# A change to a kernel

A Trainium2 kernel in Tile for eight cores. Each change is traced through the code before it is run; then its result is given, and at the end why.

## The inputs

From the reference program:

~~~python
D_MODEL = 1024
BATCH = 1
SEQ = 512
DEPTH = 1
PLE_DIM = 256
CONV_CH = 512
CONV_WIDTH = 31
ATTN_HEADS = 4
ATTN_HD = 64
ATTN_VD = 2 * ATTN_HD
ATTN_QK = ATTN_HEADS * 2 * ATTN_HD
ATTN_W = ATTN_HEADS * ATTN_VD
POOL_CH = 512
POOL_WINDOWS = (2, 4, 8, 16)
POOL_GROUPS = 4
POOL_GC = POOL_CH // POOL_GROUPS
N_BRANCH = 3
D_FF = 4 * D_MODEL
REL_BUCKETS = 32
REL_MAX_DIST = 128
Q_BLOCK = 128
EPS = 1e-6
IN_SPLITS = (CONV_CH, CONV_CH, ATTN_QK, ATTN_QK, ATTN_W, POOL_CH, N_BRANCH * D_MODEL)
D_IN = CONV_CH * 2 + ATTN_QK * 2 + ATTN_W + POOL_CH + N_BRANCH * D_MODEL
kernel_name = "hybrid_gated_conv_diffattn_pool_block"
_drawn_inputs = setup_float32
def setup_float32(seed: int = 0) -> dict:
    key = jax.random.key(0)
    ks = jax.random.split(key, 32)
    f32 = jnp.float32
    def nrm(k, shape, fan_in):
        return jax.random.normal(k, shape, f32) * (fan_in ** -0.5)
    def gain(k, shape):
        return 1.0 + 0.05 * jax.random.normal(k, shape, f32)
    def small(k, shape):
        return 0.02 * jax.random.normal(k, shape, f32)
    L = DEPTH
    return {
        "x": jax.random.normal(ks[0], (BATCH, SEQ, D_MODEL), f32),
        "p": jax.random.normal(ks[1], (DEPTH, BATCH, SEQ, PLE_DIM), f32),
        "rel_bias": 0.5 * jax.random.normal(ks[2], (REL_BUCKETS, ATTN_HEADS), f32),
        "g_pre_mix": gain(ks[3], (L, D_MODEL)),
        "w_in": nrm(ks[4], (L, D_MODEL, D_IN), D_MODEL),
        "conv_dw_w": nrm(ks[5], (L, CONV_WIDTH, 1, CONV_CH), CONV_WIDTH),
        "conv_dw_b": small(ks[6], (L, CONV_CH)),
        "conv_ln_g": gain(ks[7], (L, CONV_CH)),
        "conv_ln_b": small(ks[8], (L, CONV_CH)),
        "w_conv_out": nrm(ks[9], (L, CONV_CH, D_MODEL), CONV_CH),
        "lam_p": 0.1 * jax.random.normal(ks[10], (L, 4, ATTN_HD), f32),
        "subln_g": gain(ks[11], (L, ATTN_VD)),
        "w_attn_out": nrm(ks[12], (L, ATTN_W, D_MODEL), ATTN_W),
        "pool_w": nrm(ks[13], (L, POOL_GROUPS, POOL_GC, POOL_GC), POOL_GC),
        "pool_scale": gain(ks[14], (L, POOL_CH)),
        "w_pool_out": nrm(ks[15], (L, POOL_CH, D_MODEL), POOL_CH),
        "w_out": nrm(ks[16], (L, D_MODEL, D_MODEL), D_MODEL),
        "g_post_mix": gain(ks[17], (L, D_MODEL)),
        "g_pre_mlp": gain(ks[18], (L, D_MODEL)),
        "w_mlp_in": nrm(ks[19], (L, D_MODEL, D_FF), D_MODEL),
        "w_mlp_out": nrm(ks[20], (L, D_FF, D_MODEL), D_FF),
        "g_post_mlp": gain(ks[21], (L, D_MODEL)),
        "w_ple_proj": nrm(ks[22], (L, PLE_DIM, D_MODEL), PLE_DIM),
        "w_ple_gate": nrm(ks[23], (L, D_MODEL, D_MODEL), D_MODEL),
    }
def setup_float32(seed=0):
    import zlib
    import numpy as np
    out = dict(_drawn_inputs(seed))
    spreads = {}
    factors = {'conv_dw_b': 3.995, 'conv_ln_g': 2.897, 'conv_ln_b': 8.0}
    for name, (base, spread) in spreads.items():
        noise = np.random.default_rng([zlib.crc32(name.encode()), seed]).standard_normal(out[name].shape)
        drawn = base * np.exp(spread * noise) if base else spread * noise
        out[name] = __import__('jax').numpy.asarray(drawn.astype(out[name].dtype))
    for name, factor in factors.items():
        out[name] = (out[name] * factor).astype(out[name].dtype)
    return out
def setup_inputs():
    return {k: jnp.asarray(v).astype(jnp.bfloat16) for k, v in setup_float32(0).items()}
~~~

## The kernel

This version passes the check below.

~~~python
import ml_dtypes
import numpy as np
import concourse.tile as tile
from concourse import bass, mybir
from concourse.libnrt import PhysicalAddress, get_dma_mask_from_physical
from concourse.replica_groups import logical_to_physical_core_id
BF = mybir.dt.bfloat16
F = mybir.dt.float32
A = mybir.AluOpType
AF = mybir.ActivationFunctionType
AX = mybir.AxisListType
S = 512
D = 1024
EPS = 1e-6
ALL = ("core_a", "core_b", "hbm")
OFF_CA, OFF_CB, OFF_Q, OFF_K, OFF_V, OFF_PU, OFF_GL = 0, 512, 1024, 1536, 2048, 2560, 3072
def input_shard_spec():
    return {
        "x": (None, ALL, None),
        "p": (None, None, ALL, None),
        "rel_bias": (None, ("core_a", "core_b")),
        "pool_scale": (None, ("core_a", "core_b")),
        "conv_dw_w": (None, None, None, ALL),
        "conv_dw_b": (None, ALL),
        "w_mlp_in": (None, None, ALL),
        "w_mlp_out": (None, ALL, None),
    }
def _bucket(n):
    if n < 16:
        return n
    v = np.float32(np.log(np.float32(n) / np.float32(16))) / np.float32(np.log(128 / 16)) * np.float32(16)
    return min(16 + int(v), 31)
def _constants():
    bf = ml_dtypes.bfloat16
    a = np.zeros((128, 704), np.float32)
    a[:, 0:128] = np.eye(128)
    for p in range(128):
        a[p, 128 + p // 2 * 2] = 1.0
        a[p, 129 + p // 2 * 2] = 1.0
        a[p, 256 + p % 64] = 0.5
    for i in range(384):
        d = 255 - i
        if d >= 0:
            a[_bucket(d), 320 + i] += 1.0
            a[31, 320 + i] -= 1.0
        else:
            a[32, 320 + i] = -1e30
    c = np.zeros((128, 384), np.float32)
    c[:, 0:128] = np.eye(128)[::-1]
    for p in range(128):
        c[p, 128 + p % 64] = 1.0
        c[p, 256 + 64 + p % 64] = 1.0
    bands = np.zeros((8, 128, 272), np.float32)
    for core in range(8):
        w = 2 ** (core // 2 + 1)
        for t in range(128):
            for tp in range(max(0, t - w + 1), t + 1):
                bands[core, tp, t] = 1.0 / w
                bands[core, tp, 144 + t] = 1.0 / min(t + 1, w)
            bands[core, t, t] -= 1.0
            bands[core, t, 144 + t] -= 1.0
        for t in range(16):
            for tp in range(128):
                if tp >= 128 + t - w + 1:
                    bands[core, tp, 128 + t] = 1.0 / w
    return a.astype(bf), c.astype(bf), bands.astype(bf)
def kernel(tc, ins, outs):
    nc = tc.nc
    V, SC, PE, GP, SY = nc.vector, nc.scalar, nc.tensor, nc.gpsimd, nc.sync
    out = outs[0]
    groups = [list(range(8))]
    a_np, c_np, bands_np = _constants()
    a_dr = nc.inline_tensor(a_np, name="csta")
    c_dr = nc.inline_tensor(c_np, name="cstb")
    bands_dr = nc.inline_tensor(bands_np, name="bands")
    hank = nc.dram_tensor("hankel", [1, 384], BF, kind="Internal")
    sync_dep = mybir.DependencyInfo(mybir.DependencyClass.Sync, mybir.DependencyReason.DATA)
    with tc.sbuf_pool(name="sb", bufs=1) as sb, tc.psum_pool(name="ps", bufs=8) as ps:
        def bank(nm, dt=F):
            return ps.tile([128, 512 if dt == F else 1024], dt, name=nm, tag="bk")
        def T(nm, shape, dt=BF, **kw):
            return sb.tile(shape, dt, name=nm, **kw)
        def tmp(nm):
            return sb.tile([128, 512], F, name=nm, tag="tmp", bufs=3)
        h_src = [T(f"hs{i}", [128, 128]) for i in range(4)]
        h_all = [T(f"ha{i}", [128, 8, 128]) for i in range(4)]
        g_src, g_all = [T(f"gs{i}", [128, 8, 64]) for i in range(3)], T("g_all", [128, 8, 192])
        u_src, u_all = T("u_src", [128, 8, 64]), T("u_all", [128, 8, 64])
        p_src, p_all = T("p_src", [128, 8, 64]), T("p_all", [128, 8, 64])
        o_src, o_all = T("o_src", [128, 8, 64]), T("o_all", [128, 8, 64])
        x1_src = [T(f"x1s{i}", [128, 128]) for i in range(4)]
        x1_all = [T(f"x1a{i}", [128, 8, 128]) for i in range(4)]
        f_src = [T(f"fs{i}", [128, 8, 128 if i < 3 else 64]) for i in range(5)]
        f_all = [T(f"fa{i}", [128, 8, 128 if i < 3 else 64]) for i in range(5)]
        y_src = [T(f"ys{i}", [128, 256]) for i in range(2)]
        y_all = [T(f"ya{i}", [128, 8, 256]) for i in range(2)]
        recv = [*h_all, g_all, u_all, p_all, o_all, *x1_all, *f_all, *y_all]
        with tc.collective(replica_groups=groups, shared_outs=[r[:] for r in recv], sems=len(recv) + 3) as cc, tc.manual_schedule():
            sems = list(cc.sems)
            def a2a(dst, src):
                sem = sems.pop()
                inc = cc.remote_dma_broadcast_einops(dst[:], src, remote_sem=sem, rearrange="R p S f -> S p R f")
                cc.wait_inc(sem, inc, acquire=[dst[:]])
            def gather(dst, src):
                sem = sems.pop()
                inc = cc.remote_dma_broadcast_einops(dst[:], src, remote_sem=sem, repeat="R p f -> S p R f")
                cc.wait_inc(sem, inc, acquire=[dst[:]])
            def memset(nm, shape, v, dt=BF):
                t = T(nm, shape, dt)
                V.memset(t[:], v)
                return t
            b3 = lambda ap, k: ap.rearrange("p (k t) -> p k t", k=k)
            bc = lambda ap, k: ap.unsqueeze(1).to_broadcast([128, k, 64])
            bt = lambda ap, k: ap.unsqueeze(2).to_broadcast([128, k, 64])
            xo, gpre, csa, oh = T("xo", [128, 512]), T("gpre", [128, 512]), T("csa", [128, 320]), T("oh", [33, 384])
            SY.dma_start(out=xo[:], in_=ins["x"][0].rearrange("t (h c) -> (t h) c", h=2))
            SC.dma_start(out=csa[:], in_=a_dr[:, 0:320])
            SY.dma_start(out=gpre[:], in_=bass.AP(ins["g_pre_mix"], 0, [[0, 64], [512, 2], [1, 512]]))
            pid = SY.partition_id()
            ident, e2, e2h = csa[:, 0:128], csa[:, 128:256], csa[:, 256:320]
            eh = memset("eh", [128, 2], -0.5, F)
            first = T("first", [128, 1], F)
            SC.activation(first[:], eh[:, 0:1], AF.Exp)
            SC.dma_start(out=oh[:], in_=a_dr[0:33, 320:704])
            up = memset("up", [128, 544], 0.0)
            rel = memset("rel", [33, 1], 1.0)
            taps = memset("taps", [16, 128], 0.0)
            rows = memset("rows", [64, 128], 0.0)
            GP.dma_start(out=rel[0:32, :], in_=ins["rel_bias"][:, :])
            GP.dma_start(out=taps[0:16, 0:64], in_=ins["conv_dw_w"][0, 0:31:2, 0, :])
            GP.dma_start(out=taps[0:15, 64:128], in_=ins["conv_dw_w"][0, 1:31:2, 0, :])
            w_in = ins["w_in"][0].rearrange("(k p) f -> p k f", p=128)
            w_in6 = w_in[:, :, 0:3072].rearrange("p k (c f) -> p k c f", c=6)
            wqk, wc = T("wqk", [128, 8, 2, 64]), T("wc", [128, 8, 2, 64])
            wvp, wgl = T("wvp", [128, 8, 192]), T("wgl", [128, 8, 384])
            cst, bands, hsb = T("cst", [128, 384]), T("bands_sb", [128, 272]), T("hsb", [128, 256])
            anti, e_even, e_odd = cst[:, 0:128], cst[:, 128:256], cst[:, 256:384]
            for i in range(2):
                SY.dma_start(out=wqk[:, :, i, :], in_=w_in6[:, :, 2 + i, bass.ds(pid * 64, 64)])
            for i in range(2):
                SY.dma_start(out=wc[:, :, i, :], in_=w_in6[:, :, i, bass.ds(pid * 64, 64)])
            warm = bank("warm")
            def heat(n):
                for _ in range(n):
                    PE.matmul(warm[:], lhsT=up[:, 0:128], rhs=up[:, 0:512], start=True, stop=True)
            heat(5)
            npow = [0]
            def power(o, i, n, scale=None, after=None):
                npow[0] += 1
                rows_ = o.shape[0]
                v = T(f"pw{npow[0]}", [128, n], F)
                if scale is None:
                    V.tensor_scalar(v[0:rows_, :], i, EPS, None, op0=A.add)
                else:
                    V.tensor_scalar(v[0:rows_, :], i, scale, EPS, op0=A.mult, op1=A.add)
                GP.tensor_tensor(o, v[0:rows_, :], eh[0:rows_, 0:n], op=A.pow)
                if after is not None:
                    V.tensor_scalar(o, o, after, None, op0=A.mult)
            xsq, msh = T("xsq", [128, 512]), T("msh", [128, 1], F)
            SC.activation(xsq[:], xo[:], AF.Square, scale=1.0 / 32, accum_out=msh[:])
            pairf = T("pairf", [128, 128], F)
            V.tensor_copy(pairf[:], e2)
            ms_ps = bank("ms_ps")
            PE.matmul(ms_ps[:, 0:1], lhsT=pairf[:], rhs=msh[:], start=True, stop=True)
            rsx = T("rsx", [128, 1], F)
            power(rsx[:], ms_ps[:, 0:1], 1)
            xg = T("xg", [128, 512])
            V.tensor_tensor(xg[:], xo[:], gpre[:], op=A.mult)
            dgx = T("dgx", [128, 128])
            V.tensor_scalar(dgx[:], ident, rsx[:], None, op0=A.mult)
            heat(1)
            b_ps = bank("b_ps")
            PE.matmul(b_ps[0:1, 0:384], lhsT=rel[:], rhs=oh[:], start=True, stop=True)
            b_row = T("b_row", [1, 384])
            SC.copy(b_row[:], b_ps[0:1, 0:384])
            SC.dma_start(out=hank[:, :], in_=b_row[:])
            ht_ps = bank("ht_ps")
            for c in range(4):
                PE.matmul(ht_ps[:, c * 128:(c + 1) * 128], lhsT=xg[:, c * 128:(c + 1) * 128], rhs=dgx[:], start=True, stop=True)
            for c in range(4):
                src = ht_ps[:, c * 128:(c + 1) * 128].rearrange("p (t h) -> p h t", h=2)
                dst = h_src[c][:].rearrange("p (h t) -> p h t", h=2)
                if c % 2:
                    SC.copy(dst, src)
                else:
                    hs_ins = V.tensor_copy(dst, src)
            for c in range(4):
                gather(h_all[c], h_src[c][:])
            h_of = lambda k: h_all[k % 4][:, :, (k // 4) * 64:(k // 4) * 64 + 64]
            korder = (0, 4, 1, 5, 2, 6, 3, 7)
            ld = SY.dma_start(out=cst[:], in_=c_dr[:, :])
            tc.add_manual_dep(ld.ins, hs_ins.ins.name, sync_dep, reason="exchanges first")
            SY.dma_start(out=hsb[:], in_=bass.AP(hank, 0, [[1, 128], [1, 256]]))
            SY.dma_start(out=wvp[:, :, 128:192], in_=w_in6[:, :, 5, bass.ds(pid * 64, 64)])
            w_last = SY.dma_start(out=wvp[:, :, 0:128], in_=w_in[:, :, bass.ds((pid // 2) * 128 + OFF_V, 128)])
            pw = T("pw", [64, 128])
            SY.dma_start(out=pw[:], in_=ins["pool_w"][0].rearrange("g c d -> (g c) d")[bass.ds(pid * 64, 64), :])
            SY.dma_start(out=bands[:], in_=bands_dr[bass.ds(pid, 1), :, :].rearrange("a p f -> (a p) f"))
            spot, r0 = {}, 0
            for nm in ("conv_dw_b", "conv_ln_g", "conv_ln_b", "pool_scale", "subln_g", "g_post_mix", "g_pre_mlp", "g_post_mlp"):
                if nm == "conv_dw_b":
                    n = 1
                    GP.dma_start(out=rows[0:1, 0:64], in_=ins[nm][0:1, :])
                else:
                    n = ins[nm].shape[1] // 128
                    GP.dma_start(out=rows[r0:r0 + n, :], in_=ins[nm][0].rearrange("(k p) -> k p", p=128))
                spot[nm] = (r0, r0 + n)
                r0 += n
            lamp = T("lamp", [128, 4, 64])
            GP.dma_start(out=lamp[:].rearrange("p a b -> p (a b)"),
                         in_=ins["lam_p"][0].rearrange("a b -> (a b)").unsqueeze(0).partition_broadcast(128).rearrange("p a f -> p (a f)"))
            p_own = T("p_own", [64, 256])
            for t in y_all:
                GP.memset(t[:], 0.0)
            flight = [w_last]
            def held(ins_, n=3):
                if len(flight) >= n:
                    tc.add_manual_dep(ins_.ins, flight[-n].ins.name, sync_dep, reason="keep the DMA queue short")
                flight.append(ins_)
            def load_w(nm, src, kt, n, step):
                w = T(nm, [128, kt, n])
                v = src.rearrange("(k p) f -> p k f", p=128)
                for i in range(0, kt, step):
                    held(SY.dma_start(out=w[:, i:i + step, :], in_=v[:, i:i + step, :]))
                return w
            v_gl = w_in[:, :, bass.ds(pid * 384 + OFF_GL, 384)]
            for i in range(0, 8, 2):
                held(SY.dma_start(out=wgl[:, i:i + 2, :], in_=v_gl[:, i:i + 2, :]), 4)
            wpo = load_w("wpo", ins["w_pool_out"][0], 4, D, 1)
            wco = load_w("wco", ins["w_conv_out"][0], 4, D, 1)
            wao = load_w("wao", ins["w_attn_out"][0], 4, D, 1)
            wo = T("wo", [128, 8, D])
            wo_v = ins["w_out"][0].rearrange("(k p) f -> p k f", p=128)
            wo_pieces = [(kk, i * 256) for kk in (0, 4) for i in range(4)]
            def load_wo(pieces, after=None, n=3):
                for kk, c in pieces:
                    ld = SY.dma_start(out=wo[:, kk:kk + 4, c:c + 256], in_=wo_v[:, kk:kk + 4, c:c + 256])
                    if after is not None:
                        tc.add_manual_dep(ld.ins, after.ins.name, sync_dep, reason="exchanges first")
                    after = None
                    held(ld, n)
            load_wo(wo_pieces[:4])
            w2, wpp, wpg = T("w2", [128, 4, D]), T("wpp", [128, 2, D]), T("wpg", [128, 8, D])
            wpg_v = ins["w_ple_gate"][0].rearrange("(k p) f -> p k f", p=128)
            def load_gate(r, n=3):
                for k in r:
                    held(SY.dma_start(out=wpg[:, k, :], in_=wpg_v[:, k, :]), n)
            def load_rest(after):
                w2_v = ins["w_mlp_out"][0].rearrange("(k p) f -> p k f", p=128)
                for k in (4, 6):
                    ld = SY.dma_start(out=w1[:, k:k + 2, :], in_=w1_v[:, k:k + 2, :])
                    if k == 4:
                        tc.add_manual_dep(ld.ins, after.ins.name, sync_dep, reason="exchanges first")
                    held(ld)
                for k in range(4):
                    held(SY.dma_start(out=w2[:, k, :], in_=w2_v[:, k, :]))
                load_gate(range(2, 8))
            qT, kT = memset("qT", [128, S], 0.0), memset("kT", [128, S], 0.0)
            neg512, ones1 = memset("neg512", [128, 128], -1.0 / 512), memset("ones1", [128, 128], 1.0)
            c512, c128 = memset("c512", [128, 1], 1.0 / 512), memset("c128", [128, 1], 1.0 / 128)
            onesh = memset("onesh", [64, 128], 0.5)
            c4096, c1024 = memset("c4096", [128, 1], 1.0 / 4096), memset("c1024", [128, 1], 1.0 / 1024)
            heat(2)
            tp_ps = bank("tp_ps", BF)
            PE.transpose(tp_ps[:, 0:16], taps[:], ident[0:16, 0:16])
            wt = T("wt", [128, 16], F)
            V.tensor_copy(wt[:], tp_ps[:, 0:16])
            dg = T("dg", [128, 16, 64])
            V.tensor_tensor(dg[:], e2h.unsqueeze(1).to_broadcast([128, 16, 64]),
                            wt[:].unsqueeze(2).to_broadcast([128, 16, 64]), op=A.mult)
            xT_ps = bank("xT_ps", BF)
            for c in range(4):
                PE.transpose(xT_ps[:, c * 128:(c + 1) * 128], xo[:, c * 128:(c + 1) * 128], ident)
            xT = T("xT", [128, 512])
            V.tensor_copy(xT[:].rearrange("p (h c t) -> p c h t", h=2, c=4), xT_ps[:, 0:512].rearrange("p (c t h) -> p c h t", h=2, c=4))
            heat(2)
            def block(t, w, m0, m1, r):
                for i in r:
                    PE.matmul(t[:], lhsT=w[:, korder[i], m0:m1], rhs=h_of(korder[i]), start=i == 0, stop=i == 7)
            wqk_f, wc_f = wqk[:].rearrange("p k c f -> p k (c f)"), wc[:].rearrange("p k c f -> p k (c f)")
            qk, cab = bank("qk"), bank("cab")
            for w, t, r in ((wqk_f, qk, (0, 2)), (wc_f, cab, (0, 2)), (wqk_f, qk, (2, 4)), (wc_f, cab, (2, 4)), (wqk_f, qk, (4, 8))):
                block(t, w, 0, 128, range(*r))
            SC.activation(qT[0:64, :], qk[0:64, :], AF.Copy, scale=0.125)
            V.tensor_copy(kT[0:64, :], qk[64:128, :])
            block(cab, wc_f, 0, 128, range(4, 8))
            nm, pr, sm, rc, dgi, s_ps = {}, {}, {}, {}, {}, {}
            def scores(i):
                n = (i + 1) * 128
                s_ps[i] = s = bank("s_ps")
                PE.matmul(s[:, 0:n], lhsT=qT[:, i * 128:(i + 1) * 128], rhs=kT[:, 0:n], start=True, stop=False)
                if i:
                    PE.matmul(s[:, n - 256:n], lhsT=anti, rhs=hsb[:], start=False, stop=True)
                else:
                    PE.matmul(s[:, 0:128], lhsT=anti, rhs=hsb[:, 128:256], start=False, stop=True)
            def rowmax(i):
                n = (i + 1) * 128
                nm[i] = T(f"nm{i}", [128, 1], F)
                V.tensor_reduce(nm[i][:], s_ps[i][:, 0:n], axis=AX.X, op=A.max, negate=True)
            def expo(i):
                n = (i + 1) * 128
                pr[i], sm[i] = T(f"pr{i}", [128, n]), T(f"sm{i}", [128, 1], F)
                SC.activation(pr[i][:], s_ps[i][:, 0:n], AF.Exp, bias=nm[i][:], accum_out=sm[i][:])
            def recip(i):
                rc[i], dgi[i] = T(f"rc{i}", [128, 1], F), T(f"dg{i}", [128, 128])
                V.reciprocal(rc[i][:], sm[i][:])
                V.tensor_scalar(dgi[i][:], ident, rc[i][:], None, op0=A.mult)
            for i in (3, 2, 1, 0):
                scores(i)
            cth = T("cth", [64, S])
            SC.activation(cth[:], cab[64:128, :], AF.Tanh, scale=0.5)
            rowmax(3)
            expo(3)
            V.scalar_tensor_tensor(up[0:64, 30:542], cth[:], 1.0, cab[0:64, :], op0=A.add, op1=A.mult)
            V.tensor_copy(up[64:128, 29:541], up[0:64, 30:542])
            for i in (2, 1, 0):
                rowmax(i)
                expo(i)
                recip(i + 1)
            vp = T("vp", [128, 4, 192])
            vps = {}
            def vp_mm(t):
                vps[t] = bank("vp_ps")
                for i, k in enumerate(korder):
                    for hh in range(2):
                        PE.matmul(vps[t][hh * 64:hh * 64 + 64, 0:192], lhsT=h_of(k)[:, 2 * t + hh, :], rhs=wvp[:, k, :], start=i == 0, stop=i == 7)
            vp_mm(0)
            rt_ps = bank("rt_ps", BF)
            PE.transpose(rt_ps[:, 0:64], rows[:], ident[0:64, 0:64])
            vp_mm(1)
            recip(0)
            cols = T("cols", [128, 64], F)
            V.tensor_copy(cols[:], rt_ps[:, 0:64])
            V.tensor_copy(vp[:, 0, :], vps[0][:, 0:192])
            V.tensor_copy(vp[:, 1, :], vps[1][:, 0:192])
            col = lambda nm: cols[:, spot[nm][0]:spot[nm][1]]
            cv = bank("cv")
            for j in range(16):
                h2 = (j % 2) * 64
                PE.matmul(cv[h2:h2 + 64, :], lhsT=dg[:, j, :], rhs=up[:, 2 * j:2 * j + 512], start=j < 2, stop=j >= 14)
            SC.activation(u_src[:].rearrange("p s t -> p (s t)"), cv[:], AF.Identity, bias=col("conv_dw_b"))
            a2a(u_all, u_src[:])
            lngh, g08 = T("lngh", [128, 8], F), T("g08", [128, 1], F)
            V.tensor_scalar(lngh[:], cols[:, spot["conv_ln_g"][0]:spot["conv_ln_b"][1]], 0.5, None, op0=A.mult)
            V.tensor_scalar(g08[:], col("subln_g"), 0.8, None, op0=A.mult)
            lprod, lsum = T("lprod", [128, 2, 64], F), T("lsum", [128, 2], F)
            V.tensor_tensor(lprod[:], lamp[:, 0:4:2, :], lamp[:, 1:4:2, :], op=A.mult)
            V.reduce_sum(lsum[:], lprod[:], axis=AX.X)
            lexp, nlam = T("lexp", [128, 2], F), T("nlam", [128, 1], F)
            SC.activation(lexp[:], lsum[:], AF.Exp)
            V.tensor_scalar(nlam[:], lexp[:, 1:2], lexp[:, 0:1], -0.2, op0=A.subtract, op1=A.add)
            pts, pt = {}, {}
            def p_mm(i):
                pts[i] = bank("pt_ps")
                for j in range(i + 1):
                    PE.matmul(pts[i][:, j * 128:(j + 1) * 128], lhsT=pr[i][:, j * 128:(j + 1) * 128], rhs=dgi[i][:], start=True, stop=True)
            def p_ev(i):
                n = (i + 1) * 128
                pt[i] = T(f"pt{i}", [128, n])
                if i % 2:
                    SC.copy(pt[i][:], pts[i][:, 0:n])
                else:
                    V.tensor_copy(pt[i][:], pts[i][:, 0:n])
            o_ps = bank("o_ps")
            def pv(i):
                for j in range(i + 1):
                    PE.matmul(o_ps[:, i * 128:(i + 1) * 128], lhsT=vp[:, j, 0:128], rhs=pt[i][:, j * 128:(j + 1) * 128], start=j == 0, stop=j == i)
            p_mm(3)
            p_ev(3)
            vp_mm(2)
            V.tensor_copy(vp[:, 2, :], vps[2][:, 0:192])
            p_mm(2)
            p_ev(2)
            vp_mm(3)
            V.tensor_copy(vp[:, 3, :], vps[3][:, 0:192])
            p_mm(1)
            p_ev(1)
            p_mm(0)
            p_ev(0)
            pv(2)
            pv(1)
            pv(0)
            pv(3)
            usum = T("usum", [128, 64])
            with nc.allow_low_precision("mean operand"):
                V.tensor_reduce(usum[:], u_all[:].rearrange("p r t -> p t r"), axis=AX.X, op=A.add)
            V.tensor_copy(o_src[:].rearrange("p s t -> p (s t)"), o_ps[:])
            a2a(o_all, o_src[:])
            pp = bank("pp")
            for j in range(4):
                bd = bands[:, 0:128] if j else bands[:, 144:272]
                PE.matmul(pp[0:64, j * 128:(j + 1) * 128], lhsT=vp[:, j, 128:192], rhs=bd, start=True, stop=j == 0)
                if j:
                    PE.matmul(pp[0:64, j * 128:j * 128 + 16], lhsT=vp[:, j - 1, 128:192], rhs=bands[:, 128:144], start=False, stop=True)
            p_mix = T("p_mix", [64, 512])
            SC.copy(p_mix[:], pp[0:64, :])
            def bcast(nm, r, by=None):
                d = T(nm + "_d", [64, 64])
                V.tensor_scalar(d[:], ident[0:64, 0:64], r, None, op0=A.mult)
                t = bank(nm)
                PE.matmul(t[:, 0:64], lhsT=by[:] if by is not None else ones1[0:64, :], rhs=d[:], start=True, stop=True)
                return t[:, 0:64]
            gl = {}
            def gate_mm(i, r):
                if i not in gl:
                    gl[i] = bank("gl")
                block(gl[i], wgl, i * 128, (i + 1) * 128, r)
            def gate_act(i):
                act = SC.activation(g_src[i][:], gl[i][:].rearrange("p (s t) -> p s t", s=8), AF.Tanh, scale=0.5)
                sem, dst = sems.pop(), g_all[:, :, i * 64:(i + 1) * 64]
                inc = cc.remote_dma_broadcast_einops(dst, g_src[i][:], remote_sem=sem, rearrange="R p S f -> S p R f")
                cc.wait_inc(sem, inc, acquire=[dst])
                return act
            gate_mm(0, range(4))
            p2 = bank("p2")
            PE.matmul(p2[:], lhsT=pw[:], rhs=p_mix[:], start=True, stop=True)
            SC.activation(p_src[:].rearrange("p s t -> p (s t)"), p2[:], AF.Copy, scale=col("pool_scale"))
            a2a(p_all, p_src[:])
            xc = bank("xc")
            for i in range(4):
                o = xc[:, i * 64:(i + 1) * 64]
                PE.matmul(o, lhsT=e_even, rhs=u_all[:, 2 * i, :], start=True, stop=False)
                PE.matmul(o, lhsT=e_odd, rhs=u_all[:, 2 * i + 1, :], start=False, stop=False)
                PE.matmul(o, lhsT=neg512[:], rhs=usum[:], start=False, stop=True)
            sqc, xcs = T("sqc", [128, 256]), T("xcs", [128, 256], F)
            SC.activation(sqc[:], xc[:, 0:256], AF.Square)
            V.tensor_tensor(b3(xcs[:], 4), b3(xc[:, 0:256], 4), bt(lngh[:, 0:4], 4), op=A.mult)
            gate_mm(0, range(4, 8))
            gate_act(0)
            va = bank("va")
            for i in range(4):
                PE.matmul(va[0:64, 0:1], lhsT=sqc[:, i * 64:(i + 1) * 64], rhs=c512[:], start=i == 0, stop=i == 3)
            rv = T("rv", [64, 1], F)
            power(rv[:], va[0:64, 0:1], 1)
            oc, osq = T("oc", [128, 256], F), T("osq", [128, 256])
            V.scalar_tensor_tensor(b3(oc[:], 4), o_all[:, 1:8:2, :], nlam[:], o_all[:, 0:8:2, :], op0=A.mult, op1=A.add)
            SC.activation(osq[:], oc[:], AF.Square)
            gate_mm(1, range(8))
            gate_act(1)
            rvb = bcast("rvb", rv[:])
            os_ps = bank("os_ps")
            for j in range(2):
                PE.matmul(os_ps[:, j:j + 1], lhsT=osq[:, j * 128:(j + 1) * 128], rhs=c128[:], start=True, stop=True)
            z, zt, cs = T("z", [128, 256]), T("zt", [128, 256]), T("cs", [128, 256])
            V.tensor_tensor(b3(z[:], 4), b3(xcs[:], 4), bc(rvb, 4), op=A.mult)
            ors, od = T("ors", [128, 2], F), T("od", [128, 2, 128])
            power(ors[:], os_ps[:, 0:2], 2)
            for i in range(4):
                V.tensor_scalar(z[:, i * 64:(i + 1) * 64], z[:, i * 64:(i + 1) * 64], lngh[:, 4 + i:5 + i], None, op0=A.add)
            SC.activation(zt[:], z[:], AF.Tanh)
            for j in range(2):
                V.tensor_scalar(od[:, j, :], ident, ors[:, j:j + 1], None, op0=A.mult)
            gate_mm(2, range(8))
            load_wo(wo_pieces[4:], gate_act(2), 4)
            held(SY.dma_start(out=p_own[:], in_=ins["p"][0, 0]), 4)
            w1 = T("w1", [128, 8, 512])
            w1_v = ins["w_mlp_in"][0].rearrange("(k p) f -> p k f", p=128)
            for k in (0, 2):
                held(SY.dma_start(out=w1[:, k:k + 2, :], in_=w1_v[:, k:k + 2, :]), 4)
            wpp_v = ins["w_ple_proj"][0].rearrange("(k p) f -> p k f", p=128)
            for k in range(2):
                held(SY.dma_start(out=wpp[:, k, :], in_=wpp_v[:, k, :]), 4)
            load_gate(range(2), 4)
            gates = g_all[:].rearrange("p r f -> p (r f)")
            pms = T("pms", [128, 256])
            V.tensor_tensor(b3(pms[:], 4), p_all[:, 0:8:2, :], p_all[:, 1:8:2, :], op=A.add)
            V.scalar_tensor_tensor(cs[:], zt[:], 1.0, z[:], op0=A.add, op1=A.mult)
            ob_ps = bank("ob_ps")
            PE.matmul(ob_ps[:, 0:256], lhsT=ones1[:], rhs=od[:].rearrange("p h t -> p (h t)"), start=True, stop=True)
            on = T("on", [128, 256])
            V.scalar_tensor_tensor(on[:], oc[:], g08[:], ob_ps[:, 0:256], op0=A.mult, op1=A.mult)
            def project(t, w, act, kt, r=range(8), d0=0):
                for d in r:
                    for k in range(kt):
                        PE.matmul(t[:, (d - d0) * 64:(d - d0 + 1) * 64], lhsT=w[:, k, d * 128:(d + 1) * 128], rhs=act[:, k * 64:(k + 1) * 64], start=k == 0, stop=k == kt - 1)
            yp, ya, yc = [None, None], [None, None], [None, None]
            m1, m2, m3, mg = [T(n, [128, 512]) for n in ("m1", "m2", "m3", "mg")]
            for i in range(2):
                r, sl = range(4 * i, 4 * i + 4), slice(i * 256, i * 256 + 256)
                yp[i], ya[i], yc[i] = bank("yp"), bank("ya"), bank("yc")
                project(yp[i], wpo, pms, 4, r, 4 * i)
                project(ya[i], wao, on, 4, r, 4 * i)
                project(yc[i], wco, cs, 4, r, 4 * i)
                g2 = gates[:, 1024 + i * 256:1280 + i * 256]
                if i:
                    yps = T("yps", [128, 256])
                    SC.copy(yps[:], yp[i][:, 0:256])
                    GP.tensor_tensor(m2[:, sl], g2, yps[:], op=A.mult)
                    GP.tensor_tensor(m2[:, sl], m2[:, sl], yps[:], op=A.add)
                else:
                    V.scalar_tensor_tensor(m2[:, sl], g2, 1.0, yp[i][:, 0:256], op0=A.add, op1=A.mult)
                V.scalar_tensor_tensor(m3[:, sl], gates[:, 512 + i * 256:768 + i * 256], 1.0, ya[i][:, 0:256], op0=A.add, op1=A.mult)
                V.scalar_tensor_tensor(m1[:, sl], gates[:, i * 256:256 + i * 256], 1.0, yc[i][:, 0:256], op0=A.add, op1=A.mult)
                last, first_ = (m2, m1) if i else (m1, m2)
                V.tensor_tensor(m3[:, sl], m3[:, sl], first_[:, sl], op=A.add)
                V.tensor_tensor(mg[:, sl], last[:, sl], m3[:, sl], op=A.add)
            mo, ss = [bank(f"mo{q}") for q in range(4)], bank("ss")
            msq, mgp = T("msq", [128, 512]), tmp("mgp")
            def mo_stat(q):
                for k in (2 * q, 2 * q + 1):
                    PE.matmul(ss[0:64, 0:1], lhsT=msq[:, k * 64:(k + 1) * 64], rhs=c4096[:], start=k == 0, stop=k == 7)
            def mo_mm(q, ks):
                for k in ks:
                    for d in (2 * q, 2 * q + 1):
                        PE.matmul(mo[q][:, (d % 2) * 64:(d % 2) * 64 + 64], lhsT=wo[:, k, d * 128:(d + 1) * 128], rhs=mg[:, k * 64:(k + 1) * 64], start=k == 0 and d % 2 == 0, stop=k == 7 and d % 2 == 1)
            def w1_gain(r):
                for k in r:
                    V.tensor_scalar(w1[:, k, :], w1[:, k, :], col("g_pre_mlp")[:, k:k + 1], None, op0=A.mult)
            for q in range(4):
                mo_mm(q, range(4))
            for q in range(4):
                mo_mm(q, range(4, 8))
                sl = slice(q * 128, q * 128 + 128)
                SC.activation(msq[:, sl], mo[q][:, 0:128], AF.Square)
                V.tensor_tensor(b3(mgp[:, sl], 2), b3(mo[q][:, 0:128], 2), bt(col("g_post_mix")[:, 2 * q:2 * q + 2], 2), op=A.mult)
                if q:
                    mo_stat(q - 1)
            mo_stat(3)
            r1 = T("r1", [64, 1], F)
            power(r1[:], ss[0:64, 0:1], 1)
            warm = bank("warm")
            pt_p = bank("pt_p", BF)
            for k in range(2):
                PE.transpose(pt_p[:, k * 64:(k + 1) * 64], p_own[:, k * 128:(k + 1) * 128], ident[0:64, 0:64])
            heat(3)
            r1b = bcast("r1b", r1[:], onesh)
            heat(3)
            t1, x1sq = tmp("t1"), T("x1sq", [128, 512])
            blk = lambda t, k: t[k // 2][:, (k % 2) * 64:(k % 2) * 64 + 64]
            pT, pjs, c1 = T("pT", [128, 128]), T("pjs", [128, 512]), tmp("c1")
            SC.copy(pT[:], pt_p[:, 0:128])
            pj = bank("pj")
            for k in range(2):
                for hh in range(2):
                    PE.matmul(pj[hh * 64:hh * 64 + 64, :], lhsT=pT[:, k * 64:(k + 1) * 64], rhs=wpp[:, k, hh * 512:(hh + 1) * 512], start=k == 0, stop=k == 1)
            for i in range(4):
                sl = slice(i * 128, (i + 1) * 128)
                V.tensor_tensor(b3(t1[:, sl], 2), b3(mgp[:, sl], 2), bc(r1b, 2), op=A.mult)
                x1_ins = V.tensor_tensor(x1_src[i][:], t1[:, sl], xT[:, sl], op=A.add)
                gather(x1_all[i], x1_src[i][:])
                if i == 2:
                    w1_gain(range(0, 2))
            load_rest(x1_ins)
            w1_gain(range(2, 4))
            SC.activation(pjs[:], pj[:], AF.Copy, scale=0.5)
            x1g = tmp("x1g")
            def x1_gate(r):
                for k in r:
                    for hh in range(2):
                        PE.matmul(x1g_ps[hh * 64:hh * 64 + 64, :], lhsT=blk(x1_src, k), rhs=wpg[:, k, hh * 512:(hh + 1) * 512], start=k == 0, stop=k == 7)
            x1g_ps = bank("x1g_ps")
            x1_gate(range(2))
            x1t_ps, s2 = bank("x1t_ps", BF), bank("s2")
            for k in range(8):
                hh = (k // 4) * 64
                PE.transpose(x1t_ps[hh:hh + 64, (k % 4) * 128:(k % 4 + 1) * 128], blk(x1_src, k), ident)
            for i in range(4):
                SC.activation(x1sq[:, i * 128:(i + 1) * 128], x1_src[i][:], AF.Square)
            V.tensor_tensor(c1[:], x1t_ps[:, 0:512], pjs[:], op=A.add)
            w1_gain(range(4, 8))
            a_sb = T("a_sb", [128, 4, 512])
            hid = [bank(f"hid{b}") for b in range(4)]
            def h_mm(b, k):
                rhs = x1_all[k // 2][:, :, (k % 2) * 64:(k % 2) * 64 + 64]
                PE.matmul(hid[b][:], lhsT=w1[:, k, b * 128:(b + 1) * 128], rhs=rhs, start=k == 0, stop=k == 7)
            for k in range(4):
                for b in range(4):
                    h_mm(b, k)
            for b in range(4):
                for k in range(4, 8):
                    h_mm(b, k)
                rl = sb.tile([128, 512], BF, name="rl", bufs=2)
                SC.activation(rl[:], hid[b][:], AF.Relu)
                V.tensor_tensor(a_sb[:, b, :], rl[:], rl[:], op=A.mult)
            for k in range(8):
                for hh in (0, 64):
                    PE.matmul(s2[hh:hh + 64, 0:1], lhsT=x1sq[:, k * 64:(k + 1) * 64], rhs=c1024[:], start=k == 0, stop=k == 7)
            v2, e3 = T("v2", [128, 1], F), T("e3", [128, 1], F)
            V.tensor_scalar(v2[:], s2[:, 0:1], EPS, None, op0=A.add)
            V.scalar_tensor_tensor(e3[:], v2[:], EPS, v2[:], op0=A.mult, op1=A.mult)
            fsq, fg = T("fsq", [128, 512]), T("fg", [128, 512])
            fsum = {}
            pieces = ((0, 1), (2, 3), (4, 5), (6,), (7,))
            def f_mm(d):
                i = min(d // 2, 3) + (d == 7)
                o = (d - pieces[i][0]) * 64
                for h2 in range(2 if d == 7 else 1):
                    sl = slice(h2 * 256, h2 * 256 + 256) if d == 7 else slice(0, 512)
                    n = (sl.stop - sl.start) // 64
                    fp = bank("fp")
                    for k in range(4):
                        PE.matmul(fp[:, 0:n * 64], lhsT=w2[:, k, d * 128:(d + 1) * 128], rhs=a_sb[:, k, sl], start=k == 0, stop=k == 3)
                    dst = f_src[i][:, sl.start // 64:sl.stop // 64, o:o + 64]
                    src = fp[:, 0:n * 64].rearrange("p (s t) -> p s t", s=n)
                    if d in (1, 3) or (d == 7 and h2 == 0):
                        V.tensor_copy(dst, src)
                    else:
                        SC.copy(dst, src)
                if d == pieces[i][-1]:
                    a2a(f_all[i], f_src[i][:])
            fst = {}
            def f_red(i):
                n = 64 * len(pieces[i])
                if i < 4:
                    t = T("fsum", [128, 128], F, bufs=2)
                    V.tensor_reduce(t[:, 0:n], f_all[i][:].rearrange("p r f -> p f r"), axis=AX.X, op=A.add)
                else:
                    t = bank("fsum")
                    for r in range(8):
                        PE.matmul(t[:, 0:n], lhsT=ident, rhs=f_all[i][:, r, :], start=r == 0, stop=r == 7)
                fst[i] = t
            def f_post(i):
                n, o, t = 64 * len(pieces[i]), pieces[i][0] * 64, fst[i]
                SC.activation(fsq[:, o:o + n], t[:, 0:n], AF.Square)
                V.tensor_tensor(b3(fg[:, o:o + n], n // 64), b3(t[:, 0:n], n // 64), bt(col("g_post_mlp")[:, pieces[i][0]:pieces[i][-1] + 1], n // 64), op=A.mult)
            def f_stat(i):
                for k in pieces[i]:
                    for hh in (0, 64):
                        PE.matmul(s3[hh:hh + 64, 0:1], lhsT=fsq[:, k * 64:(k + 1) * 64], rhs=c1024[:], start=k == 0, stop=k == 7)
            def f_gate(i, halves=(0, 1)):
                for q in halves:
                    for k in pieces[i]:
                        for hh in range(2):
                            c = hh * 512 + q * 256
                            PE.matmul(fgg[q][hh * 64:hh * 64 + 64, 0:256], lhsT=fg[:, k * 64:(k + 1) * 64], rhs=wpg[:, k, c:c + 256], start=k == 0, stop=k == 7)
            def f_tr(i):
                for k in pieces[i]:
                    hh = (k // 4) * 64
                    PE.transpose(fgt[hh:hh + 64, (k % 4) * 128:(k % 4 + 1) * 128], fg[:, k * 64:(k + 1) * 64], ident)
            def f_use(i):
                f_stat(i)
                f_gate(i)
                f_tr(i)
            for d in range(4):
                f_mm(d)
            f_red(0)
            f_mm(4)
            f_post(0)
            f_mm(5)
            f_red(1)
            f_mm(6)
            f_post(1)
            f_mm(7)
            s3, fgg, fgt = bank("s3"), [bank("fgg0"), bank("fgg1")], bank("fgt", BF)
            f_use(0)
            f_use(1)
            x1_gate(range(2, 4))
            f_red(2)
            f_post(2)
            f_red(3)
            f_post(3)
            f_red(4)
            f_post(4)
            f_stat(2)
            f_tr(2)
            f_stat(3)
            f_tr(3)
            f_gate(2)
            f_stat(4)
            v3, r3 = T("v3", [128, 1], F), T("r3", [128, 1], F)
            V.tensor_scalar(v3[:], s3[:, 0:1], e3[:], None, op0=A.add)
            GP.tensor_tensor(r3[:], v3[:], eh[:, 0:1], op=A.pow)
            f_tr(4)
            x1_gate(range(4, 8))
            for q in range(2):
                SC.copy(x1g[:, q * 256:(q + 1) * 256], x1g_ps[:, q * 256:(q + 1) * 256])
                for i in (3, 4):
                    f_gate(i, (q,))
            pre, gt, pr2, x2 = tmp("pre"), T("gt", [128, 512]), T("pr2y", [128, 512]), T("x2", [128, 512])
            fs_ = m3
            hv = [slice(0, 256), slice(256, 512)]
            for i, sl in enumerate(hv):
                SC.activation(fs_[:, sl], fgt[:, sl], AF.Copy, scale=r3[:])
                GP.tensor_tensor(x2[:, sl], fs_[:, sl], c1[:, sl], op=A.add)
                V.scalar_tensor_tensor(pre[:, sl], fgg[i][:, 0:256], r3[:], x1g[:, sl], op0=A.mult, op1=A.add)
            ov = out[0].rearrange("(r t) (h n) -> h t r n", t=64, h=2)
            for i, sl in enumerate(hv):
                SC.activation(gt[:, sl], pre[:, sl], AF.Tanh, scale=0.5)
                V.tensor_tensor(pr2[:, sl], gt[:, sl], pjs[:, sl], op=A.mult)
                V.tensor_tensor(y_src[i][:], pr2[:, sl], x2[:, sl], op=A.add)
            y_sems = [sems.pop() for _ in range(2)]
            for arm in tc.SwitchCoreId([mybir.EngineType.Pool], n=256):
                me = arm.logical % 8
                core = [PhysicalAddress.from_phys(logical_to_physical_core_id(arm.logical - me + r, arm.node_id_4), node_id=arm.node_id_4) for r in range(8)]
                masks = [get_dma_mask_from_physical(c.phys, core[0].phys) for c in core]
                for i in range(2):
                    if me:
                        cc.remote_dma(y_all[i][:, me, :], y_src[i][:], remote_sem=y_sems[i], pid=core[0].pnc, routing_id=core[0].rid, dma_engine_mask=masks[me])
                    else:
                        cc.wait_inc(y_sems[i], sum(bin(m).count("1") for m in masks[1:]), acquire=[y_all[i][:]])
            for i, sl in enumerate(hv):
                for hh in range(2):
                    GP.dma_start(out=out[0, 0:64, hh * 512 + sl.start:hh * 512 + sl.stop], in_=y_src[i][hh * 64:hh * 64 + 64, :])
            for i, sl in enumerate(hv):
                for hh in range(2):
                    (SC if hh else SY).dma_start(out=ov[hh][:, 1:8, sl], in_=y_all[i][hh * 64:hh * 64 + 64, 1:8, :])
~~~

## The check

Each version is built for the chip and then run in the instruction-level simulator with its race detector on. The run must end, and the outputs must be finite and agree with the reference within bounds. A version can fail by a data race, a semaphore race, a deadlock, NaN or inf, wrong values, a read of memory that it has not written, or a refusal by the build. The simulator fills memory that was never written with NaN and refuses most reads of bytes that still belong to an earlier tile. Tile gives a tile its slot at its first write; tiles of one tag take their slots in the order in which the code first writes them, while other ready work may be reordered; a deadlock over slots is found when the kernel is built.

## Change 1, to the kernel above

~~~diff
--- before.py
+++ after.py
@@ -258,7 +258,7 @@
             qT, kT = memset("qT", [128, S], 0.0), memset("kT", [128, S], 0.0)
             neg512, ones1 = memset("neg512", [128, 128], -1.0 / 512), memset("ones1", [128, 128], 1.0)
             c512, c128 = memset("c512", [128, 1], 1.0 / 512), memset("c128", [128, 1], 1.0 / 128)
-            onesh = memset("onesh", [64, 128], 0.5)
+            c1024b, ones_f, eps4 = memset("c1024b", [128, 128], 1.0 / 1024), memset("ones_f", [128, 1], 1.0, F), memset("eps4", [128, 1], 4 * EPS, F)
             c4096, c1024 = memset("c4096", [128, 1], 1.0 / 4096), memset("c1024", [128, 1], 1.0 / 1024)
             heat(2)
             tp_ps = bank("tp_ps", BF)
@@ -279,11 +279,11 @@
                     PE.matmul(t[:], lhsT=w[:, korder[i], m0:m1], rhs=h_of(korder[i]), start=i == 0, stop=i == 7)
             wqk_f, wc_f = wqk[:].rearrange("p k c f -> p k (c f)"), wc[:].rearrange("p k c f -> p k (c f)")
             qk, cab = bank("qk"), bank("cab")
-            for w, t, r in ((wqk_f, qk, (0, 2)), (wc_f, cab, (0, 2)), (wqk_f, qk, (2, 4)), (wc_f, cab, (2, 4)), (wqk_f, qk, (4, 8))):
+            for w, t, r in ((wqk_f, qk, (0, 2)), (wc_f, cab, (0, 2)), (wqk_f, qk, (2, 8))):
                 block(t, w, 0, 128, range(*r))
             SC.activation(qT[0:64, :], qk[0:64, :], AF.Copy, scale=0.125)
             V.tensor_copy(kT[0:64, :], qk[64:128, :])
-            block(cab, wc_f, 0, 128, range(4, 8))
+            block(cab, wc_f, 0, 128, range(2, 8))
             nm, pr, sm, rc, dgi, s_ps = {}, {}, {}, {}, {}, {}
             def scores(i):
                 n = (i + 1) * 128
@@ -452,6 +452,8 @@
                 V.tensor_scalar(od[:, j, :], ident, ors[:, j:j + 1], None, op0=A.mult)
             gate_mm(2, range(8))
             load_wo(wo_pieces[4:], gate_act(2), 4)
+            lnx = T("lnx", [128, 1], F)
+            SC.activation(lnx[:], ones_f[:], AF.Ln)
             held(SY.dma_start(out=p_own[:], in_=ins["p"][0, 0]), 4)
             w1 = T("w1", [128, 8, 512])
             w1_v = ins["w_mlp_in"][0].rearrange("(k p) f -> p k f", p=128)
@@ -475,30 +477,27 @@
                         PE.matmul(t[:, (d - d0) * 64:(d - d0 + 1) * 64], lhsT=w[:, k, d * 128:(d + 1) * 128], rhs=act[:, k * 64:(k + 1) * 64], start=k == 0, stop=k == kt - 1)
             yp, ya, yc = [None, None], [None, None], [None, None]
             m1, m2, m3, mg = [T(n, [128, 512]) for n in ("m1", "m2", "m3", "mg")]
+            ys = [[T(f"y{n}{i}", [128, 256]) for i in range(2)] for n in "pac"]
             for i in range(2):
                 r, sl = range(4 * i, 4 * i + 4), slice(i * 256, i * 256 + 256)
                 yp[i], ya[i], yc[i] = bank("yp"), bank("ya"), bank("yc")
-                project(yp[i], wpo, pms, 4, r, 4 * i)
-                project(ya[i], wao, on, 4, r, 4 * i)
-                project(yc[i], wco, cs, 4, r, 4 * i)
-                g2 = gates[:, 1024 + i * 256:1280 + i * 256]
-                if i:
-                    yps = T("yps", [128, 256])
-                    SC.copy(yps[:], yp[i][:, 0:256])
-                    GP.tensor_tensor(m2[:, sl], g2, yps[:], op=A.mult)
-                    GP.tensor_tensor(m2[:, sl], m2[:, sl], yps[:], op=A.add)
-                else:
-                    V.scalar_tensor_tensor(m2[:, sl], g2, 1.0, yp[i][:, 0:256], op0=A.add, op1=A.mult)
-                V.scalar_tensor_tensor(m3[:, sl], gates[:, 512 + i * 256:768 + i * 256], 1.0, ya[i][:, 0:256], op0=A.add, op1=A.mult)
-                V.scalar_tensor_tensor(m1[:, sl], gates[:, i * 256:256 + i * 256], 1.0, yc[i][:, 0:256], op0=A.add, op1=A.mult)
-                last, first_ = (m2, m1) if i else (m1, m2)
-                V.tensor_tensor(m3[:, sl], m3[:, sl], first_[:, sl], op=A.add)
-                V.tensor_tensor(mg[:, sl], last[:, sl], m3[:, sl], op=A.add)
+                for t, w, act, o in ((yp[i], wpo, pms, ys[0][i]), (ya[i], wao, on, ys[1][i]), (yc[i], wco, cs, ys[2][i])):
+                    project(t, w, act, 4, r, 4 * i)
+                    SC.copy(o[:], t[:, 0:256])
+            for i in range(3):
+                g_i = g_all[:, :, i * 64:(i + 1) * 64]
+                V.tensor_scalar(g_i, g_i, 1.0, None, op0=A.add)
+            for i in range(2):
+                sl = slice(i * 256, i * 256 + 256)
+                for m, o, t in ((m2, 1024, ys[0][i]), (m3, 512, ys[1][i]), (m1, 0, ys[2][i])):
+                    V.tensor_tensor(m[:, sl], gates[:, o + i * 256:o + 256 + i * 256], t[:], op=A.mult)
+                V.tensor_tensor(m3[:, sl], m3[:, sl], m2[:, sl], op=A.add)
+                V.tensor_tensor(mg[:, sl], m1[:, sl], m3[:, sl], op=A.add)
             mo, ss = [bank(f"mo{q}") for q in range(4)], bank("ss")
             msq, mgp = T("msq", [128, 512]), tmp("mgp")
             def mo_stat(q):
                 for k in (2 * q, 2 * q + 1):
-                    PE.matmul(ss[0:64, 0:1], lhsT=msq[:, k * 64:(k + 1) * 64], rhs=c4096[:], start=k == 0, stop=k == 7)
+                    PE.matmul(ss[:, 0:64], lhsT=c1024b[:], rhs=msq[:, k * 64:(k + 1) * 64], start=k == 0, stop=k == 7)
             def mo_mm(q, ks):
                 for k in ks:
                     for d in (2 * q, 2 * q + 1):
@@ -516,14 +515,14 @@
                 if q:
                     mo_stat(q - 1)
             mo_stat(3)
-            r1 = T("r1", [64, 1], F)
-            power(r1[:], ss[0:64, 0:1], 1)
+            lnv, r1b = T("lnv", [128, 64], F), T("r1b", [128, 64], F)
+            SC.activation(lnv[:], ss[:, 0:64], AF.Ln, bias=eps4[:])
+            SC.activation(r1b[:], lnv[:], AF.Exp, scale=-0.5)
             warm = bank("warm")
             pt_p = bank("pt_p", BF)
             for k in range(2):
                 PE.transpose(pt_p[:, k * 64:(k + 1) * 64], p_own[:, k * 128:(k + 1) * 128], ident[0:64, 0:64])
             heat(3)
-            r1b = bcast("r1b", r1[:], onesh)
             heat(3)
             t1, x1sq = tmp("t1"), T("x1sq", [128, 512])
             blk = lambda t, k: t[k // 2][:, (k % 2) * 64:(k % 2) * 64 + 64]
@@ -535,7 +534,7 @@
                     PE.matmul(pj[hh * 64:hh * 64 + 64, :], lhsT=pT[:, k * 64:(k + 1) * 64], rhs=wpp[:, k, hh * 512:(hh + 1) * 512], start=k == 0, stop=k == 1)
             for i in range(4):
                 sl = slice(i * 128, (i + 1) * 128)
-                V.tensor_tensor(b3(t1[:, sl], 2), b3(mgp[:, sl], 2), bc(r1b, 2), op=A.mult)
+                V.tensor_tensor(b3(t1[:, sl], 2), b3(mgp[:, sl], 2), bc(r1b[:], 2), op=A.mult)
                 x1_ins = V.tensor_tensor(x1_src[i][:], t1[:, sl], xT[:, sl], op=A.add)
                 gather(x1_all[i], x1_src[i][:])
                 if i == 2:
@@ -558,6 +557,7 @@
                 SC.activation(x1sq[:, i * 128:(i + 1) * 128], x1_src[i][:], AF.Square)
             V.tensor_tensor(c1[:], x1t_ps[:, 0:512], pjs[:], op=A.add)
             w1_gain(range(4, 8))
+            SC.activation(lnx[:], ones_f[:], AF.Tanh)
             a_sb = T("a_sb", [128, 4, 512])
             hid = [bank(f"hid{b}") for b in range(4)]
             def h_mm(b, k):
~~~

### Trace

1. The diff, hunk by hunk.
 - Constants: `onesh` [64,128] is removed. `c1024b` [128,128] bf16, `ones_f` [128,1] fp32 and `eps4` [128,1] fp32 are added.
 - qk/cab: the same eight k-steps per bank, interleaved as qk 0-2, cab 0-2, qk 2-8, cab 2-8.
 - After `gate_act(2)`: new tile `lnx` [128,1] and an `AF.Ln` activation on it.
 - Projections: six new SBUF tiles from `T(f"y{n}{i}", [128, 256])`, n in "pac"; ScalarE evacuates all six PSUM banks; `g_all` gets 1.0 added in place; the mixing becomes plain VectorE multiplies and adds. `yps` and the GpSimd pair go.
 - `mo_stat`: the output moves from `ss[0:64, 0:1]` to `ss[:, 0:64]`, with `c1024b` stationary.
 - r1: `power` and `bcast` are replaced by Ln and Exp into `lnv` and `r1b`, both [128,64] fp32 in SBUF.
 - The x1 loop reads `r1b[:]`. A Tanh into `lnx` is added after `w1_gain(range(4, 8))`.

2. Constants. Does anything still read `onesh`? Its one reader was `bcast("r1b", r1[:], onesh)`, which is deleted. `bcast("rvb", rv[:])` uses `ones1`. `c1024b`, `ones_f` and `eps4` are written by `V.memset` inside `memset` before their readers. `c4096` is merely unread.

3. qk/cab order. `block` sets `start=i == 0, stop=i == 7`. For qk, i runs 0,1 then 2..7; for cab, 0,1 then 2..7. Each bank gets one start at i=0 and one stop at i=7, and no index is lost or repeated. The two groups sit in separate banks, so one group's `first_mm` cannot clear the other's bits. The operands are unchanged. This closes.

4. `lnx`. `SC.activation(lnx[:], ones_f[:], AF.Ln)` reads a written tile; ln(1)=0. The later Tanh overwrites the same bytes on the same engine with finite values, and nothing reads `lnx`. The instructions only select a table.

5. Arithmetic of the new norm. Before: 0.5·(Σmo²/4096+EPS)^-0.5. After: ss = Σmo²/1024, then exp(-0.5·ln(ss+4·EPS)) = (Σmo²/1024+4·EPS)^-0.5. Factoring 4 out of the bracket gives 0.5·(Σmo²/4096+EPS)^-0.5, which is equal. With out = lhsT.T @ rhs, lhsT [128,128] of 1/1024 and rhs [128,64] put each token's sum on all 128 partitions: output [128,64], as `ss[:, 0:64]`. k=0 starts and k=7 stops, called with q=0..3 in order. The argument of Ln is at least 4e-6, so it is finite. `bc(r1b[:], 2)` broadcasts [128,64] to [128,2,64], the old shape. Closed.

6. Gates. `V.tensor_scalar(g_i, g_i, 1.0, ...)` for i=0,1,2 covers columns 0-63, 64-127 and 128-191 of every rank row. Could a peer still write them? Each slice receives once, and `cc.wait_inc(sem, inc, acquire=[dst])` precedes the access. Are the flat offsets right under the new reads? They are the old offsets 0, 512 and 1024 with i·256, and every one of the 1536 columns has been incremented once before `gates` is read. `m3 = ga·ya + gp·yp` and then `mg = m1 + m3` is the same sum with a few extra bf16 roundings. That is finite and of similar precision to the old bf16 products.

7. Projection PSUM. Six banks of tag `bk` are first written in the order yp0, ya0, yc0, yp1, ya1, yc1, and each is freed by its `SC.copy` provided that copy can run. ScalarE may read PSUM and write bf16 to SBUF. Whether the copies can run depends on slots for their destinations.

8. Those destinations. Which names do the new tiles carry? The expression gives, for "p", `yp0`, `yp1`; for "a", `ya0`, `ya1`; for "c", `yc0`, `yc1`. At the top stands `y_all = [T(f"ya{i}", [128, 8, 256]) for i in range(2)]`, which names its tiles `ya0` and `ya1` in the same pool `sb`, whose `bufs=1`. Does an equal name mean an equal tag? `T` passes `name=nm` and no tag. In this code, `sb.tile([128, 512], BF, name="rl", bufs=2)` in a loop and `T("fsum", [128, 128], F, bufs=2)` called four times rotate over two slots by name alone. So the default tag is the name, and tiles of one tag share `bufs` slots sized to the largest. Tag `ya0` has one slot of 8·256·2 = 4096 bytes per partition for two tiles.

9. Who holds the slot? `for t in y_all: GP.memset(t[:], 0.0)` writes `y_all[0]` long before the projections, so that tile has the slot by then. Its last accessors are the wait with `acquire=[y_all[i][:]]` and the closing `dma_start(out=ov[hh][:, 1:8, sl], in_=y_all[i]...)`. A tile is released only after all its accessors. The tile is also listed in `shared_outs`: it is the landing buffer of the final exchange.

10. Is the wait circular? First trip i=0: `SC.copy` into `ys[0][0]` (`yp0`, own tag) runs. The second trip, `SC.copy` into `ys[1][0]`, is that tile's first write and needs the `ya0` slot. The slot frees only after the output DMA of `y_all[0]`. That DMA follows the remote write of `y_src[0]`, which needs `x2` and `pr2`, which need `x1_src`, then `mgp`, `mo`, `mg` and `m3`, and `m3` reads `ys[1][0]`. So the copy waits on a release that depends on the copy. `ya1` does the same with `y_all[1]`.

11. Could `ys[1][0]` come before the memset and win the slot? The memset comes first in code and tiles of one tag are first written in code order, so no; reordering does not help either, since the dependency itself is a cycle. Could the size difference be refused first? Tag sharing takes the maximum size, and names are already reused in the kernel, so neither is an objection.

12. Other new names: `lnx`, `lnv`, `r1b`, `c1024b`, `ones_f`, `eps4`, `yp0/1` and `yc0/1` meet no other SBUF name. The `r1b`, `yp`, `ya` and `yc` given to `bank` belong to the PSUM pool under tag `bk`. Space grows by only a few KiB, so no sum is taken.

13. Weighing. The norm algebra, accumulation groups, gate update and table preloads all close. The one fault is the name collision on `ya0` and `ya1`: one slot, an older tile live to the end, and a newer tile on the path to that end. It holds on every schedule. The forecast is a slot deadlock found when the kernel is built. A lesser possibility is that the reuse shows up as a stale-tile read or a refusal instead.

Verdict before the run: it deadlocks (chance of passing: 4 in 100).

### Result

The version deadlocked.

~~~text
concourse.bass_interp.DeadlockException: Deadlock detected!
Tile ya0_661 (needed by I-701, InstTensorCopy from kernel.py::486) is waiting for a slot of tag 'ya0' (without tag= or offset=, a tile's tag is its name) of pool 'sb' (bufs=1); all of that tag's slots are held by ya0_138.
If the tiles on a line above must be live at the same time, raise bufs= for their tag or give some of them another tag.
Core 0, ins I-718, InstTensorCopy from kernel.py::486 deadlocked waiting for instruction I-701, InstTensorCopy from kernel.py::486 to start in instruction I-718
Core 0, ins I-738, InstTensorCopy from kernel.py::486 deadlocked waiting for instruction I-718, InstTensorCopy from kernel.py::486 to start in instruction I-738
Core 0, ins I-777, InstTensorTensor from kernel.py::493 deadlocked waiting for instruction I-701, InstTensorCopy from kernel.py::486 to complete in instruction I-777
Core 0, ins I-778, InstTensorTensor from kernel.py::493 deadlocked waiting for instruction I-718, InstTensorCopy from kernel.py::486 to complete in instruction I-778
Core 0, ins I-778, InstTensorTensor from kernel.py::493 deadlocked waiting for instruction I-777, InstTensorTensor from kernel.py::493 to start in instruction I-778
Core 0, ins I-779, InstTensorTensor from kernel.py::494 deadlocked waiting for instruction I-777, InstTensorTensor from kernel.py::493 to complete in instruction I-779
Core 0, ins I-779, InstTensorTensor from kernel.py::494 deadlocked waiting for instruction I-778, InstTensorTensor from kernel.py::493 to start in instruction I-779
Core 0, ins I-780, InstTensorTensor from kernel.py::495 deadlocked waiting f
~~~

## Trying a fix

Steps 8 to 10 found this fault: the copy at line 486, I-701, needs `ya0_661`, while `ya0_138`, which is `y_all[0]`, holds the one slot of tag `ya0`. The same clash awaits `ya1`. The repair gives all four attention and convolution copies tags whose earlier tiles die before the projections.

~~~diff
--- before.py
+++ after.py
@@ -478,5 +478,5 @@
             yp, ya, yc = [None, None], [None, None], [None, None]
             m1, m2, m3, mg = [T(n, [128, 512]) for n in ("m1", "m2", "m3", "mg")]
-            ys = [[T(f"y{n}{i}", [128, 256]) for i in range(2)] for n in "pac"]
+            ys = [[T(n, [128, 256]) for n in pair] for pair in (("yp0", "yp1"), ("sqc", "osq"), ("z", "zt"))]
             for i in range(2):
                 r, sl = range(4 * i, 4 * i + 4), slice(i * 256, i * 256 + 256)
~~~

`sqc` and `osq` are last read by variance matmuls, `z` and `zt` by the write of `cs`, which the `yc` matmuls read; no release depends on a new copy. The shapes are equal. A plain rename would bring SBUF to about 212704 bytes per partition against roughly 212992 usable; this sharing keeps it near 210656. The remaining risks are that space total and a fault in the new norm or gate update that the deadlock hid. Chance of passing: 88 in 100.

The patched version passed the check.

The run confirms the name clash and its cure, though the patched version was not run on a chip. New names for `ya0` and `ya1` alone would have mended the deadlock; sharing the older tags, for the `yc` copies too, is for space, and no run showed that space was short. Nothing of the change is given up.

## Why change 1 failed

The rule is that tiles given neither `tag=` nor `offset=` take their name as tag, and that tiles of one tag in pool `sb` share that tag's one slot unless `bufs=` is given for them; the deadlock message states the first half itself. A slot is reusable only once every accessor of its holder is done. Here the holder, `y_all[0]`, is used by the final exchange and output DMA, and those depend on the very copy that waits for its slot. Before the change the projections wrote no SBUF tile named like `y_all`'s: `ya` was only a name given to `bank`, whose tiles lie in another pool under tag `bk`.

On a chip. The build stops while the instructions are being ordered, so no program exists and nothing reaches a chip.

The trace in hindsight. The forecast and its cause were right, and steps 8 to 10 decided it. The slot size recounts to 8·256·2 = 4096 bytes. One detail is false: step 12 lists `r1b` among the names given to `bank`, but the change deletes `bcast("r1b", r1[:], onesh)`, so no bank bears that name any more; the forecast does not rest on it. Step 10's chain passes through `x1_src`, which holds, since `c1` and `x1g` come from it. The patched version keeps the new norm, gate update and table activations, so the doubts closed in steps 3 to 7 are borne out in the simulator. Step 13's lesser possibility of a stale read or a refusal did not occur.

To carry over. When a change adds tiles whose names are formatted from loop variables, expand every name and compare it with all names already in that pool. An equal name without `tag=` or `offset=` shares slots, and with `bufs=1` it deadlocks if the older tile's release depends on the newer one.
